# A change to a kernel

A Trainium2 kernel in raw Bass. Each change is traced through the code before it is run; then its result is given, and at the end why.

## The inputs

From the reference program:

~~~python
D_MODEL = 1024
BATCH = 1
SEQ = 512
DEPTH = 1
CHUNK = 64
Q_BLOCK = 128
ROPE_THETA = 10000.0
NORM_EPS = 1e-6
DA_HEADS = 4
DA_QK_DIM = 64
DA_V_DIM = 2 * DA_QK_DIM
DA_WIDTH = DA_HEADS * DA_V_DIM
HG_HEADS = 4
HG_DIM = 128
HG_WIDTH = HG_HEADS * HG_DIM
RW_HEADS = 8
RW_DIM = 64
RW_WIDTH = RW_HEADS * RW_DIM
RW_DECAY_LORA = 64
RW_A_LORA = 64
RW_V_LORA = 32
RW_GATE_LORA = 128
RW_GN_EPS = 64e-5
RW_COLS = (RW_WIDTH, RW_WIDTH, RW_WIDTH, RW_DECAY_LORA, RW_A_LORA, RW_GATE_LORA)
RW_SHIFT_WIDTH = sum(RW_COLS)
RW_SPLIT_IDX = tuple(np.cumsum(RW_COLS)[:-1].tolist())
N_BRANCHES = 3
FFN_HIDDEN = -(-8 * D_MODEL // (3 * 256)) * 256
ADA_WIDTH = 6 * D_MODEL
COL_SIZES = (
    2 * DA_HEADS * DA_QK_DIM, 2 * DA_HEADS * DA_QK_DIM, DA_WIDTH,
    HG_WIDTH, HG_WIDTH, HG_WIDTH, HG_WIDTH,
    RW_SHIFT_WIDTH,
    N_BRANCHES * D_MODEL,
)
IN_COLS = sum(COL_SIZES)
SPLIT_IDX = tuple(np.cumsum(COL_SIZES)[:-1].tolist())
~~~

The reference program's inputs, by name, type and shape:

~~~text
x: float32 [1, 512, 1024]
c: float32 [1, 1024]
positions: int32 [1, 512]
ada_w: float32 [1, 1024, 6144]
ada_b: float32 [1, 6144]
norm_mix_w: float32 [1, 1024]
norm_ffn_w: float32 [1, 1024]
w_in: float32 [1, 1024, 8448]
da_lambda: float32 [1, 4, 64]
da_subln_w: float32 [1, 128]
hg_lb: float32 [1, 512]
hg_norm_w: float32 [1, 128]
rw_mu: float32 [1, 1792]
rw_w0: float32 [1, 512]
rw_w2: float32 [1, 64, 512]
rw_a0: float32 [1, 512]
rw_a2: float32 [1, 64, 512]
rw_g2: float32 [1, 128, 512]
rw_k_k: float32 [1, 512]
rw_k_a: float32 [1, 512]
rw_r_k: float32 [1, 8, 64]
rw_gn_w: float32 [1, 512]
rw_gn_b: float32 [1, 512]
rw_v0: float32 [0, 512]
rw_v1: float32 [0, 512, 32]
rw_v2: float32 [0, 32, 512]
w_branch_a: float32 [1, 512, 1024]
w_branch_b: float32 [1, 512, 1024]
w_branch_c: float32 [1, 512, 1024]
w_out: float32 [1, 1024, 1024]
ffn_w_in: float32 [1, 1024, 5632]
ffn_w_out: float32 [1, 2816, 1024]
final_norm_w: float32 [1024]
~~~

## The kernel

This version passes the check below. Parts that the changes do not touch are left out, as marked.

~~~python
from contextlib import ExitStack
import concourse.bass as bass
from concourse import mybir
F32 = mybir.dt.float32
F32R = mybir.dt.float32r
U8 = mybir.dt.uint8
I32 = mybir.dt.int32
ALU = mybir.AluOpType
ACT = mybir.ActivationFunctionType
AX_X = mybir.AxisListType.X
P = 128
D = 1024
T = 512
KC = D // P
TB = T // P
# ... lines 16 to 23 left out
LEVELS = 7
RW_LEVELS = 6
# ... lines 26 to 33 left out
EARLY = [
    [("rw lora", 2), ("rw kk", 2), ("rw kn", 4)] + [(("rw sums", n), 4) for n in range(3)]
    + [("rw pro", 2)] + [(("rw lev", i), 1) for i in range(1, RW_LEVELS - 1)]
# ... lines 37 to 39 left out
    [(("hg z", 0), 2), (("hg z", 1), 2)] + [(("hg sc", lev), 1) for lev in range(1, LEVELS + 1)]
    + [("hg past", 2), ("hg left", 1)] + [(("hg tok", c), 1) for c in range(TB)] + [("hg ss", 2), ("hg end", 0)],
# ... lines 42 to 73 left out
def panel_stream(w_in, ada_w, wbr, w_out, f_in, f_out):
    def stationary(w, col, kc=KC):
        return w.rearrange("(k p) n -> p k n", p=P)[:, 0:kc, col:col + 256]
    def moving(w, half, col):
        return w.rearrange("(k p) n -> p k n", p=P)[:, 4 * half:4 * half + 4, col:col + 512]
# ... lines 79 to 124 left out
def bank_plan():
# ... lines 126 to 157 left out
    def inverse_start(n):
# ... lines 159 to 161 left out
        for ab in range(2):
            for g in range(2):
                b.add("rw sc", n, ab, g)
# ... lines 165 to 214 left out
    for lev in range(LEVELS):
        for half in range(2):
            b.add("hg sc", lev, half)
# ... lines 218 to 258 left out
        for which in range(2):
# ... lines 260 to 282 left out
def build(nc, x, ada_w, w_in, wba, wbb, wbc, w_out, f_in, f_out, w2, a2, g2,
# ... lines 284 to 286 left out
    with ExitStack() as ctx:
# ... lines 288 to 311 left out
        def at(name, kb, shape, dt=F32):
            n = 2 if dt == U8 else 4
            for extent in shape[1:]:
                n *= extent
            assert kb * 1024 + n <= size, (name, kb + n / 1024, size / 1024)
            return nc.alloc_sbuf_tensor_at(name, shape, dt, offset=base + int(kb * 1024))
# ... lines 318 to 328 left out
        gate_lo = at("gate_lo", 56, [P, T])
        bonus = at("bonus", 58, [8, T])
        lora_w = at("lora_w", 60, [P, 2, T])
        lora_in = at("lora_in", 64, [P, T])
        u_prev = at("u_prev", 66, [P, 2, T + 1])
        decay = at("decay", 72, [P, 4, T])
        shifted = at("shifted", 80, [P, 32, 65])
        cum = at("cum", 88.125, [P, 4, T])
        squares = at("squares", 0, [P, 4, T])
        kfac = at("kfac", 8, [P, 4, T])
        restart = at("restart", 8, [P, T])
        AR = at("AR", 0, [P, 4, 8, 2, 64])
        BK = at("BK", 72, [P, 4, 8, 2, 64])
        X = at("X", 16, [P, 8, 64])
        LX = at("LX", 18, [P, 8, 64])
        XT = [at("XT0", 20, [P, 8, 64]), at("XT1", 22, [P, 8, 64])]
        UV = [[at(f"UV{p}{ab}", 24 + 4 * p + 2 * ab, [P, T]) for ab in range(2)] for p in range(2)]
        SC = [[at(f"SC{p}{ab}", 40 + 8 * p + 4 * ab, [P, 8, P]) for ab in range(2)] for p in range(2)]
        KBtok = [at(f"KBtok{ab}", 88.25 + 2 * ab, [P, T]) for ab in range(2)]
        rhs_u = at("rhs_u", 92.25, [P, 2, 256])
        M = at("M", 94.25, [P, 4, 64])
        epi = at("epi", 48, [P, 4, T])
        epi2 = at("epi2", 72, [P, 4, T])
        ob_hi = at("ob_hi", 16, [P, 4, T], F32R)
        ob_lo = at("ob_lo", 24, [P, 4, T], F32R)
        Z = at("Z", 40, [P, 4, T])
        Hb = at("Hb", 24, [P, 4, T])
        Hq = at("Hq", 32, [P, 4, T])
        Hg = at("Hg", 16, [P, 4, T])
        Hk = at("Hk", 48, [P, 4, T])
        Hv = at("Hv", 56, [P, TB, T])
# ... lines 360 to 366 stand in the diff
        oa_hi = at("oa_hi", 32, [P, 4, T], F32R)
        oa_lo = at("oa_lo", 40, [P, 4, T], F32R)
        qk = at("qk", 48, [P, 2, 4, T])
        v_tok = at("v_tok", 64, [P, TB, T])
        cos_sin = at("cos_sin", 92, [P, 2, T])
        rot = at("rot", 76, [P, 4, T])
        prob = at("prob", 72, [P, 3, 2, T])
        probT = [at("probT0", 84, [P, T]), at("probT1", 90, [P, T])]
        turns = at("turns", 70, [P, T])
        pos_i = at("pos_i", 70, [P, T], I32)
        ang = at("ang", 64, [P, 3, T])
        att = at("att", 86, [P, T])
        att2 = at("att2", 88, [P, T])
        lam_in = at("lam_in", 95.25, [P, 256])
        sg = [at("sg0", 0, [P, 3, 2, T])[:, :, :, :], at("sg1", 48, [P, 3, 2, T])[:, :, :, :]]
        sg += [nc.alloc_sbuf_tensor_at(f"sg{2 + n}", [P, 3, 2, T], F32, offset=place)[:, :, :, :] for n, place in enumerate(h_place)]
        br = [at("br0", 12, [P, 2, T])[:, :, :], at("br1", 72, [P, 2, T])[:, :, :]]
        br += [nc.alloc_sbuf_tensor_at(f"br{2 + n}", [P, 2, T], F32, offset=place + 12 * 1024)[:, :, :]
               for n, place in enumerate(h_place)]
        mg_hi = at("mg_hi", 60, [P, KC, T], F32R)
        mg_lo = at("mg_lo", 76, [P, KC, T], F32R)
        mg = at("mg", 92, [P, 2, T])
        spare_hi = at("spare_hi", 36, [P, 2048], F32R)
        spare_lo = at("spare_lo", 44, [P, 2048], F32R)
        x1 = at("x1", 0, [P, TB, D])
        x1_norm = at("x1_norm", 16, [P, TB, D])
        h_tmp2 = at("h_tmp2", 32, [P, 2, T])
        hid = at("hid", 16, [P, FFN // P, T])
        d_hi = at("d_hi", 60, [P, 4, T], F32R)
        d_lo = at("d_lo", 68, [P, 4, T], F32R)
        f_tmp = at("f_tmp", 76, [P, 2, T])
# ... lines 398 to 401 left out
        bank_free = [ctx.enter_context(nc.semaphore(f"bank{b}_free")) for b in range(BANKS)]
        raw_loaded = [ctx.enter_context(nc.semaphore(f"raw{s}_loaded")) for s in range(RAW)]
        def sem(name):
            return ctx.enter_context(nc.semaphore(name))
        s_act_step = sem("act_step")
        s_ada_step = sem("ada_step")
        s_angles = sem("angles")
        s_c_act = sem("c_act")
        s_constants_in = sem("constants_in")
        s_cos_sin = sem("cos_sin")
        s_d_hi = sem("d_hi")
        s_d_lo = sem("d_lo")
        s_da_hi = sem("da_hi")
        s_da_lo = sem("da_lo")
        s_da_out = sem("da_out")
        s_da_p = sem("da_p")
        s_da_rstd = sem("da_rstd")
        s_da_sq = sem("da_sq")
        s_down_k = sem("down_k")
        s_dve_step = sem("dve_step")
        s_ffn_sig = sem("ffn_sig")
        s_rms = sem("rms")
        s_rstd = sem("rstd")
        s_final_weight_in = sem("final_weight_in")
        s_gate_bias_in = sem("gate_bias_in")
        s_gmul = sem("gmul")
        s_h_hi = sem("h_hi")
        s_h_lo = sem("h_lo")
        s_hg_e_b = sem("hg_e_b")
        s_hg_e_last = sem("hg_e_last")
# ... lines 432 to 438 stand in the diff
        s_hg_q_b = sem("hg_q_b")
        s_hg_state = sem("hg_state")
        s_hg_lev = sem("hg_lev")
        s_hg_ln = sem("hg_ln")
        s_hg_ls_less_z = sem("hg_ls_less_z")
        s_hg_out = sem("hg_out")
        s_hg_rel = sem("hg_rel")
        s_hg_rstd = sem("hg_rstd")
        s_hg_split = sem("hg_split")
        s_hg_sq = sem("hg_sq")
        s_lam_dot = sem("lam_dot")
        s_lam_exp = sem("lam_exp")
        s_lambda_in = sem("lambda_in")
        s_lora_in = sem("lora_in")
        s_masks = sem("masks")
        s_masks_in = sem("masks_in")
        s_max = sem("max")
        s_merged = sem("merged")
        s_mg_hi = sem("mg_hi")
        s_mg_sum = sem("mg_sum")
        s_normed = sem("normed")
        s_panel_hi = sem("panel_hi")
        s_panel_taken = sem("panel_taken")
        s_panel_used = sem("panel_used")
        s_positions_in = sem("positions_in")
        s_roped = sem("roped")
        s_rw_e_bk = sem("rw_e_bk")
        s_rw_e_r = sem("rw_e_r")
        s_rw_factor = sem("rw_factor")
        s_rw_recip = sem("rw_recip")
# ... lines 469 to 498 left out
        def up(semaphore):
            counts[semaphore.name] = counts.get(semaphore.name, 0) + 1
            return counts[semaphore.name]
        def bank_of(*use):
            return psum[plan.of[use][0]]
        def full(*use):
            bank, k = plan.of[use]
            return bank_full[bank], k + 1
# ... lines 507 to 548 left out
        SS, RSTD, OM_MU, OM_KA, BLAST, HLAST, MX, RS, LR, NLAM, SUBW, NB, SUM, FAC = (
            0, 4, 8, 22, 42, 74, 90, 96, 98, 100, 101, 104, 110, 116)
        def col(k, n=1):
            return small[:, k:k + n]
        def blk16(k):
            return small[:, k:k + 16]
        HALF = (slice(0, 64), slice(64, 128))
# ... lines 556 to 560 left out
        def halves(tile, s):
            return tile[:, :, :].rearrange("p a (n s) -> p (a n) s", s=2 * s)
# ... lines 563 to 576 left out
        def _(pool):
            for tb in range(TB):
                pool.dma_start(x_in[:, tb, :], x[tb * P:tb * P + P, :]).then_inc(s_x_in[tb], 16)
            pool.wait_ge(s_panel_taken, 7)
            pool.dma_start(lev_f32[:, :, :], levels.rearrange("p (l c) -> p l c", c=64)).then_inc(s_masks_in, 16)
            def gate_bias(g):
                pool.dma_start(gate_row[:, g, :], gate_b[3 * D * g + 2 * D:3 * D * g + 3 * D].rearrange(
                    "(a n) -> a n", a=1).to_broadcast([P, D])).then_inc(s_gate_bias_in, 16)
            gate_bias(0)
            pool.dma_start(lora_w[0:64, 0, :], w2).then_inc(s_lora_in, 16)
            pool.dma_start(lora_w[64:128, 0, :], a2).then_inc(s_lora_in, 16)
            pool.dma_start(lora_w[:, 1, :], g2).then_inc(s_lora_in, 16)
            pool.wait_ge(s_masks_in, 16)
            nc.gpsimd.tensor_copy(lev64[:, :, :], lev_f32[:, :, :]).then_inc(s_masks, 1)
            pool.wait_ge(s_masks, up(s_masks))
            pool.wait_ge(s_rw_state, 1)
            pool.dma_start(pos_i[:, :], positions.rearrange("(a n) -> a n", a=1).to_broadcast([P, T])
                           ).then_inc(s_positions_in, 16)
            pool.dma_start(lam_in[:, :], lam.rearrange("(a n) -> a n", a=1).to_broadcast([P, 256])
                           ).then_inc(s_lambda_in, 16)
            def reload(dst, u, n, arrived):
                pool.wait_ge(*spilled(u + n - 2))
                pool.wait_ge(*spilled(u + n - 1))
                pool.dma_start(dst, early_out[u:u + n].rearrange("u p t -> p u t")).then_inc(arrived, 16)
            for c in range(PAIRS):
                if c >= 2:
                    pool.wait_ge(*full("rw o", c - 2))
                for ab in range(2):
                    nc.gpsimd.memset(UV[c % 2][ab][HALF[1 - ab], :], 0.0).then_inc(s_rw_zero, 1)
                    pool.wait_ge(s_rw_zero, up(s_rw_zero))
            pool.wait_ge(*full("rw o", PAIRS - 1))
            reload(Z[:, :, :], E_Z, 4, s_z_in)
# ... lines 609 to 615 stand in the diff
                if ready:
                    pool.wait_ge(*full(*ready))
                reload(br[j], E_RW + 2 * j, 2, s_branch_in[j])
                reload(sg[j].rearrange("p g m t -> p (g m) t"), e_gates(j), 6, s_gates_in[j])
            gate_bias(1)
            pool.wait_ge(s_mg_sum, 2)
            pool.dma_start(x1[:, :, :], x.rearrange("(b p) d -> p b d", p=P)).then_inc(s_x_again, 16)
            pool.wait_ge(s_x1_ready, 2 * TB)
            pool.dma_start(final_row[:, :], final_w.rearrange("(a n) -> a n", a=1).to_broadcast([P, D])
                           ).then_inc(s_final_weight_in, 16)
            for tb in range(TB):
                pool.wait_ge(s_y_ready, tb + 1)
                pool.dma_start(out[tb * P:tb * P + P, :], y[:, tb, :]).then_inc(s_stored, 16)
            pool.wait_ge(s_stored, 16 * TB)
        @block.scalar
        def _(act):
            do = nc.scalar.activation
            split_next = [0]
            def split_hi():
                m = split_next[0]
                split_next[0] += 1
                if m >= len(weights):
                    return
                src = loaded(act, weights[m])
                if freed_by[m] is not None:
                    slot_released(act, freed_by[m])
                elif m == len(weights) - 1:
                    act.wait_ge(*full("ffn", FFN // 256 - 1, 1, 1))
                do(hi_slots[slots[m]][:, 0:src.shape[1]], src, ACT.Copy).then_inc(s_panel_hi, 1)
                act.wait_ge(s_panel_hi, up(s_panel_hi))
            evicted = [0]
# ... lines 647 to 660 left out
            def norm(k, tb, src, dst):
# ... lines 662 to 665 left out
                do(dst[:, tb, :], src[:, tb, :], ACT.Square, accum_out=col(SS + tb)).then_inc(s_act_step, 1)
                act.wait_ge(s_act_step, up(s_act_step))
                do(col(RSTD + tb), col(SS + tb), ACT.Sqrt, scale=1.0 / D, bias=cst[:, C_EPS:C_EPS + 1])\
# ... lines 669 to 671 left out
                do(dst[:, tb, :], src[:, tb, :], ACT.Copy, scale=col(RSTD + tb)).then_inc(s_normed, 1)
                act.wait_ge(s_normed, up(s_normed))
            def first_h(kc):
# ... lines 675 to 678 left out
                do(h_tmp[:, kc % 2, :], bank_of("h", 0, kc)[:, :], ACT.Identity, scale=gmul[:, 0, kc:kc + 1],
                   bias=ada_cols[:, kc:kc + 1]).then_inc(free_sem("h", 0, kc), 1)
# ... lines 681 to 683 left out
            def second_h(n):
                q, kc = divmod(n, KC)
                if second_by_act(n):
# ... lines 687 to 690 left out
                    do(second_ring(n), bank_of("h", 1, q, kc)[:, 0:256], ACT.Identity, scale=gmul[:, 1, kc:kc + 1],
                       bias=ada_cols[:, 24 + kc:24 + kc + 1]).then_inc(free_sem("h", 1, q, kc), 1)
# ... lines 693 to 704 left out
            for n in range(7):
                split_hi()
                for b in (2 * n, 2 * n + 1):
# ... lines 708 to 713 left out
                    do(u_prev[:, b % 2, 1:T + 1], ps[:, :], ACT.Copy, scale=vc[:, V_MU + b:V_MU + b + 1])\
# ... lines 715 to 722 left out
            for c in range(4):
                act.wait_ge(*full("rw w", c))
                ps = bank_of("rw w", c)
                do(decay[:, c, :], ps[:, :], ACT.Sigmoid, bias=vc[:, V_W0 + c:V_W0 + c + 1]).then_inc(free_sem("rw w", c), 1)
                act.wait_ge(*freed("rw w", c))
            act.wait_ge(s_rw_k_k, 4)
            for c in range(4):
                act.wait_ge(*full("rw a", c))
                ps = bank_of("rw a", c)
                do(B[:, c, :], ps[:, :], ACT.Sigmoid, bias=vc[:, V_A0 + c:V_A0 + c + 1]).then_inc(free_sem("rw a", c), 1)
# ... lines 733 to 741 left out
            do(shifted[:, :, 1:65], chunks(cum), ACT.Exp, scale=-DECAY).then_inc(s_rw_e_r, 1)
            act.wait_ge(s_rw_e_r, up(s_rw_e_r))
            do(col(FAC, 32), chunks(cum)[:, :, 63], ACT.Exp, scale=-DECAY).then_inc(s_rw_factor, 1)
            act.wait_ge(s_rw_factor, up(s_rw_factor))
            do(cum[:, :, :], cum[:, :, :], ACT.Exp, scale=DECAY).then_inc(s_rw_e_bk, 1)
# ... lines 747 to 756 left out
            def take_first(n):
                for g in range(2):
                    act.wait_ge(*full("rw n", n, g))
                    ps = bank_of("rw n", n, g)
                    do(LX[:, 4 * g:4 * g + 4, :], by_chunk(ps[:, 0:256]), ACT.Copy, scale=-1.0)\
# ... lines 762 to 771 left out
            def take_r(c, ab):
                new = HALF[1 - ab]
                for g in range(2):
                    act.wait_ge(*full("rw r", c, ab, g))
                    ps = bank_of("rw r", c, ab, g)
                    do(rhs_u[new, g, :], ps[new, 0:256], ACT.Copy, scale=-1.0).then_inc(free_sem("rw r", c, ab, g), 1)
# ... lines 778 to 791 left out
            for i in range(1, RW_LEVELS):
                take_t(0, i)
                if i < RW_LEVELS - 1:
                    early(("rw lev", i))
            for c in range(PAIRS - 1):
                if c == 2:
                    act.wait_ge(s_lam_dot, 2)
                    do(col(LR, 2), col(LR, 2), ACT.Exp).then_inc(s_lam_exp, 1)
# ... lines 800 to 827 left out
            early(("rw fin", 4))
            take_o(c)
            act.wait_ge(s_angles, 2)
            do(cos_sin[:, :, :], ang[:, 0:2, :], ACT.Sin).then_inc(s_cos_sin, 1)
            act.wait_ge(s_cos_sin, up(s_cos_sin))
            early("rw mean")
            early("rw var")
            act.wait_ge(*freed("rw mean", 3))
            do(chunks(epi), O, ACT.Square).then_inc(s_rw_sq, 1)
            act.wait_ge(s_rw_sq, up(s_rw_sq))
            for c in range(4):
                act.wait_ge(*full("rw var", c))
                ps = bank_of("rw var", c)
                do(epi[:, c, :], ps[:, :], ACT.Ln, scale=1.0 / 64, bias=cst[:, C_GEPS:C_GEPS + 1])\
                    .then_inc(free_sem("rw var", c), 1)
                act.wait_ge(*freed("rw var", c))
            do(epi[:, :, :], epi[:, :, :], ACT.Exp, scale=-0.5).then_inc(s_rw_rstd, 1)
            act.wait_ge(s_rw_rstd, up(s_rw_rstd))
            early("rw g")
            early("rw past")
            act.wait_ge(*freed("rw g", 3))
            do(oc_hi[:, :, :], epi2[:, :, :], ACT.Copy).then_inc(s_rw_hi, 1)
            act.wait_ge(s_rw_hi, up(s_rw_hi))
            early("rw end")
            act.wait_ge(s_rw_split, 1)
            split_hi()
            act.wait_ge(s_z_in, 16)
            do(q_lev[:, :, :], Z[:, :, :], ACT.Abs).then_inc(s_act_step, 1)
            act.wait_ge(s_act_step, up(s_act_step))
            do(q_lev[:, :, :], q_lev[:, :, :], ACT.Exp, scale=-1.0).then_inc(s_act_step, 1)
            act.wait_ge(s_act_step, up(s_act_step))
# ... lines 859 to 865 stand in the diff
                act.wait_ge(*full("hg v", tb))
                ps = bank_of("hg v", tb)
                do(Hv[:, tb, :], ps[:, :], ACT.Copy).then_inc(free_sem("hg v", tb), 1)
                act.wait_ge(*freed("hg v", tb))
            early(("hg z", 0))
            early(("hg z", 1))
            act.wait_ge(s_hg_in, 16)
            do(Hg[:, :, :], Hg[:, :, :], ACT.Silu).then_inc(s_hg_silu, 1)
            act.wait_ge(s_hg_silu, up(s_hg_silu))
            act.wait_ge(s_hg_last, 1)
# ... lines 876 to 898 stand in the diff
                act.wait_ge(s_hg_near, up(s_hg_near))
            do(ST[HALF[1], :, :, 0:64].rearrange("p c h t -> p (c h) t"),
               bcast(cst[HALF[1], C_ONES:C_ONES + 64].unsqueeze(1), 64, 16, 64), ACT.Copy, scale=0.0).then_inc(s_hg_near, 1)
            act.wait_ge(s_hg_near, up(s_hg_near))
            for half in range(2):
                act.wait_ge(*full("hg x", half))
                ps = bank_of("hg x", half)
                do(ST[HALF[0], 2 * half:2 * half + 2, :, 64:128], ps[HALF[0], :].rearrange("p (c h t) -> p c h t", c=2, h=4),
                   ACT.Copy).then_inc(free_sem("hg x", half), 1)
                act.wait_ge(*freed("hg x", half))
            early("hg past")
            early("hg left")
            for c in range(TB - 1):
                act.wait_ge(*full("hg tok", c))
                do(k_tok[:, c, :], bank_of("hg tok", c)[:, :], ACT.Copy).then_inc(free_sem("hg tok", c), 1)
                act.wait_ge(*freed("hg tok", c))
            early(("hg tok", 0))
            early(("hg tok", 1))
            for c in range(TB):
                if c == 2:
                    early(("hg tok", 2))
                act.wait_ge(*full("hg o", c))
                ps = bank_of("hg o", c)
                do(q_lev[:, :, c * P:c * P + P], ps[:, :].rearrange("p (h t) -> p h t", h=4), ACT.Copy)\
                    .then_inc(free_sem("hg o", c), 1)
                act.wait_ge(*freed("hg o", c))
            early(("hg tok", 3))
            do(k_lev[:, :, :], q_lev[:, :, :], ACT.Square).then_inc(s_hg_sq, 1)
            act.wait_ge(s_hg_sq, up(s_hg_sq))
            early("hg ss")
            for h in range(4):
                act.wait_ge(*full("hg ss", h))
                ps = bank_of("hg ss", h)
                do(Z[:, h, :], ps[:, :], ACT.Ln, scale=1.0 / P, bias=cst[:, C_EPS:C_EPS + 1])\
# ... lines 933 to 935 left out
            do(Z[:, :, :], Z[:, :, :], ACT.Exp, scale=-0.5).then_inc(s_hg_rstd, 1)
# ... lines 937 to 948 left out
            for t_ in range(4 * TB + 5):
                n = (t_ % TB + 1) * P
                h = t_ // 4 - 1
                if t_ < 4 * TB:
                    for m in range(2):
# ... lines 954 to 957 left out
                        do(prob[:, t_ % 3, m, 0:n], ps[:, 0:n], ACT.Exp, scale=0.125, bias=col(NB + 2 * (t_ % 3) + m),
                           accum_out=col(SUM + 2 * (t_ % 3) + m)).then_inc(free_sem("da s", t_, m), 1)
# ... lines 960 to 977 left out
                elif h >= 0 and t_ % 4 == 2:
                    act.wait_ge(*full("da ss", h))
                    ps = bank_of("da ss", h)
                    do(att2[:, :], ps[:, :], ACT.Ln, scale=1.0 / P, bias=cst[:, C_EPS:C_EPS + 1])\
                        .then_inc(free_sem("da ss", h), 1)
                    act.wait_ge(*freed("da ss", h))
                    do(att2[:, :], att2[:, :], ACT.Exp, scale=-0.5).then_inc(s_da_rstd, 1)
# ... lines 985 to 1039 left out
            for tb in range(TB):
                act.wait_ge(s_x2_ready, 2 * tb + 2)
                do(y[:, tb, :], x1[:, tb, :], ACT.Square, accum_out=col(SS + tb)).then_inc(s_act_step, 1)
                act.wait_ge(s_act_step, up(s_act_step))
                do(col(RSTD + tb), col(SS + tb), ACT.Sqrt, scale=1.0 / D, bias=cst[:, C_EPS:C_EPS + 1])\
# ... lines 1045 to 1048 left out
        def _(dve):
            v = nc.vector
            stream_next, split_next, taken = [0], [0], [0]
            def tt(out_, a, b, op):
                return v.tensor_tensor(out_, a, b, op)
# ... lines 1054 to 1089 left out
            def take_panel():
# ... lines 1091 to 1098 left out
                tt(lo_slots[slots[m]][:, 0:n], src, hi_slots[slots[m]][:, 0:n].bitcast(F32), ALU.subtract)\
# ... lines 1100 to 1110 left out
            def row_rstd(k, tb):
                dve.wait_ge(s_rms, TB * k + tb + 1)
                v.reciprocal(col(RSTD + tb), col(RSTD + tb)).then_inc(s_rstd, 1)
# ... lines 1114 to 1119 left out
            def first_low(kc):
                dve.wait_ge(s_h_hi, kc + 1)
                tt(hlo[:, kc, :], h_tmp[:, kc % 2, :], hhi[:, kc, :].bitcast(F32), ALU.subtract).then_inc(s_h_lo, 1)
                dve.wait_ge(s_h_lo, up(s_h_lo))
            def second_scaled(n):
                q, kc = divmod(n, KC)
# ... lines 1126 to 1132 left out
            def second_low(n):
                dve.wait_ge(s_h_hi, 8 + n + 1)
                tt(second_half(hlo, n), second_ring(n), second_half(hhi, n).bitcast(F32), ALU.subtract).then_inc(s_h_lo, 1)
# ... lines 1136 to 1140 left out
            ts(col(OM_MU, 14), vc[:, V_MU:V_MU + 14], -1.0, ALU.mult, 1.0, ALU.add).then_inc(s_dve_step, 1)
            dve.wait_ge(s_dve_step, up(s_dve_step))
            ts(col(OM_KA, 4), vc[:, V_KA:V_KA + 4], -1.0, ALU.mult, 1.0, ALU.add).then_inc(s_dve_step, 1)
            dve.wait_ge(s_dve_step, up(s_dve_step))
            ts(col(SUBW), vc[:, V_SUB:V_SUB + 1], 1.0 - LAM_INIT, ALU.mult).then_inc(s_dve_step, 1)
# ... lines 1146 to 1169 left out
            for n in range(7):
                take_panel()
                for b in (2 * n, 2 * n + 1):
# ... lines 1173 to 1176 left out
                    stt(dst, ps[:, :], col(OM_MU + b), u_prev[:, b % 2, 0:T], ALU.mult, ALU.add)\
# ... lines 1178 to 1201 left out
            for c in range(4):
                dve.wait_ge(*freed("rw a", c))
                ts(kfac[:, c, :], B[:, c, :], vc[:, V_KA + c:V_KA + c + 1], ALU.mult, col(OM_KA + c), ALU.add)\
# ... lines 1205 to 1250 left out
            def angles(x_):
# ... lines 1252 to 1263 left out
                ts(turns[:, :], turns[:, :], ROUND, ALU.subtract).then_inc(s_dve_step, 1)
# ... lines 1265 to 1276 left out
            fac = col(FAC, 32).rearrange("p (a c) -> p a c", c=8)
            def begin_inverse(n):
# ... lines 1279 to 1282 left out
                for ab in range(2):
                    for g in range(2):
                        dve.wait_ge(*full("rw sc", n, ab, g))
                        ps = bank_of("rw sc", n, ab, g)
                        mask = cst[:, C_MASK + P * ab:C_MASK + P * ab + P]
                        tt(SC[n % 2][ab][:, 4 * g:4 * g + 4, :], four(ps[:, :]), bcast(mask.unsqueeze(1), P, 4, P), ALU.mult)\
                            .then_inc(free_sem("rw sc", n, ab, g), 1)
                        dve.wait_ge(*freed("rw sc", n, ab, g))
# ... lines 1291 to 1318 left out
            for i in range(1, RW_LEVELS):
                level(0, i)
                if i < RW_LEVELS - 1:
                    early(("rw lev", i))
            for c in range(PAIRS - 1):
# ... lines 1324 to 1326 left out
                elif c == 1:
                    angles(0)
                    dve.wait_ge(s_lambda_in, 16)
                    for x_ in range(2):
# ... lines 1331 to 1333 left out
                        v.reduce_sum(col(LR + x_), pair[:, 0, :], AX_X).then_inc(s_lam_dot, 1)
# ... lines 1335 to 1346 left out
            stt(col(NLAM), col(LR + 1), -LAM_INIT, col(LR), ALU.add, ALU.subtract).then_inc(s_dve_step, 1)
# ... lines 1348 to 1360 left out
                dve.wait_ge(*full("rw mean", c))
                ps = bank_of("rw mean", c)
                stt(o_rows(c), by_chunk(ps[:, :]), -1.0 / 64, o_rows(c), ALU.mult, ALU.add).then_inc(free_sem("rw mean", c), 1)
                dve.wait_ge(*freed("rw mean", c))
            for c in range(4):
                dve.wait_ge(*full("rw bv", c))
                ps = bank_of("rw bv", c)
                tt(epi2[:, c, :], V[:, c, :], ps[:, :], ALU.mult).then_inc(free_sem("rw bv", c), 1)
                dve.wait_ge(*freed("rw bv", c))
            early("rw var")
            dve.wait_ge(s_rw_rstd, 1)
            tt(O, O, chunks(epi), ALU.mult).then_inc(s_dve_step, 1)
            dve.wait_ge(s_dve_step, up(s_dve_step))
            for c in range(4):
                ts(o_rows(c), o_rows(c), vc[:, V_GNW + c:V_GNW + c + 1], ALU.mult, vc[:, V_GNB + c:V_GNB + c + 1], ALU.add)\
                    .then_inc(s_dve_step, 1)
                dve.wait_ge(s_dve_step, up(s_dve_step))
            early("rw g")
            early("rw past")
            tt(O, O, chunks(epi2), ALU.add).then_inc(s_dve_step, 1)
            dve.wait_ge(s_dve_step, up(s_dve_step))
            for c in range(4):
                dve.wait_ge(*full("rw g", c))
                ps = bank_of("rw g", c)
                tt(by_chunk(epi2[:, c, :]), o_rows(c), by_chunk(ps[:, :]), ALU.mult).then_inc(free_sem("rw g", c), 1)
                dve.wait_ge(*freed("rw g", c))
            dve.wait_ge(s_rw_hi, 1)
            tt(oc_lo[:, :, :], epi2[:, :, :], oc_hi[:, :, :].bitcast(F32), ALU.subtract).then_inc(s_rw_split, 1)
            dve.wait_ge(s_rw_split, up(s_rw_split))
            early("rw end")
            take_panel()
# ... lines 1392 to 1398 stand in the diff
            v.memset(again, 1.0).then_inc(s_dve_step, 1)
            dve.wait_ge(s_dve_step, up(s_dve_step))
            v.memset(again.rearrange("p (c t) -> p c t", c=TB)[:, :, 0:1], 0.0).then_inc(s_dve_step, 1)
            dve.wait_ge(s_dve_step, up(s_dve_step))
# ... lines 1403 to 1408 stand in the diff
            v.tensor_copy(blk16(BLAST), blk16(HLAST)).then_inc(s_hg_last, 1)
            dve.wait_ge(s_hg_last, up(s_hg_last))
            v.memset(near[:, :, :, :], 0.0).then_inc(s_dve_step, 1)
            dve.wait_ge(s_dve_step, up(s_dve_step))
            def rel(i):
# ... lines 1414 to 1422 stand in the diff
                for half in range(2):
                    dve.wait_ge(*full("hg sc", lev, half))
                    v.copy_predicated(near[:, 2 * half:2 * half + 2, :, :].rearrange("p c h t -> p (c h) t"), mask,
                                      by_chunk(bank_of("hg sc", lev, half)[:, :])).then_inc(free_sem("hg sc", lev, half), 1)
                    dve.wait_ge(*freed("hg sc", lev, half))
            for i in range(LEVELS):
                s = 1 << i
# ... lines 1430 to 1449 stand in the diff
            early("hg past")
            early("hg left")
            early(("hg tok", 0))
            dve.wait_ge(s_hg_e_last, 1)
            for c in range(TB - 1):
                dve.wait_ge(*full("hg s", c))
                ps = bank_of("hg s", c)
                if c == 0:
                    v.tensor_copy(Hs[:, 1, :, :], four(ps[:, :])).then_inc(free_sem("hg s", c), 1)
                    dve.wait_ge(*freed("hg s", c))
                else:
                    for h in range(4):
                        stt(Hs[:, c + 1, h, :], Hs[:, c, h, :], col(HLAST + TB * h + c), ps[:, h * P:h * P + P], ALU.mult, ALU.add)\
                            .then_inc(free_sem("hg s", c) if h == 3 else s_dve_step, 1)
                        if h < 3:
                            dve.wait_ge(s_dve_step, up(s_dve_step))
                    dve.wait_ge(*freed("hg s", c))
            early(("hg tok", 1))
            early(("hg tok", 2))
            early(("hg tok", TB - 1))
            early("hg ss")
            early("hg end")
            take_panel()
            dve.wait_ge(s_hg_rstd, 1)
            dve.wait_ge(s_hg_silu, 1)
            for h in range(4):
                tt(q_lev[:, h, :], q_lev[:, h, :], Z[:, h, :], ALU.mult).then_inc(s_dve_step, 1)
                dve.wait_ge(s_dve_step, up(s_dve_step))
                stt(q_lev[:, h, :], q_lev[:, h, :], vc[:, V_HGN:V_HGN + 1], Hg[:, h, :], ALU.mult, ALU.mult)\
                    .then_inc(s_hg_out, 1)
                dve.wait_ge(s_hg_out, up(s_hg_out))
            for h in range(4):
                dve.wait_ge(s_hg_hi, h + 1)
                tt(ob_lo[:, h, :], q_lev[:, h, :], ob_hi[:, h, :].bitcast(F32), ALU.subtract)\
# ... lines 1484 to 1496 left out
            for t_ in range(4 * TB + 5):
                if t_ < 4 * TB:
                    n, nb = (t_ % TB + 1) * P, NB + 2 * (t_ % 3)
                    for m in range(2):
                        dve.wait_ge(*full("da s", t_, m))
                        v.reduce_max(col(MX + m), bank_of("da s", t_, m)[:, 0:n], AX_X).then_inc(s_dve_step, 1)
                        dve.wait_ge(s_dve_step, up(s_dve_step))
                        ts(col(nb + m), col(MX + m), -0.125, ALU.mult).then_inc(s_max, 1)
                        dve.wait_ge(s_max, up(s_max))
                if 1 <= t_ <= 4 * TB:
# ... lines 1507 to 1509 left out
                    v.reciprocal(col(RS, 2), col(SUM + 2 * r, 2)).then_inc(s_dve_step, 1)
                    dve.wait_ge(s_dve_step, up(s_dve_step))
                    tt(col(LR), col(RS + 1), col(NLAM), ALU.mult).then_inc(s_dve_step, 1)
                    dve.wait_ge(s_dve_step, up(s_dve_step))
                    p0, p1 = prob[:, r, 0, 0:n], prob[:, r, 1, 0:n]
                    ts(p0, p0, col(RS), ALU.mult).then_inc(s_dve_step, 1)
                    dve.wait_ge(s_dve_step, up(s_dve_step))
                    stt(p0, p1, col(LR), p0, ALU.mult, ALU.add).then_inc(s_da_p, 1)
# ... lines 1518 to 1521 left out
                if h >= 0 and t_ % 4 == 3:
                    dve.wait_ge(s_da_rstd, h + 1)
                    stt(att[:, :], att[:, :], col(SUBW), att2[:, :], ALU.mult, ALU.mult).then_inc(s_da_out, 1)
                    dve.wait_ge(s_da_out, up(s_da_out))
                h = t_ // 4 - 2
                if h >= 0 and t_ % 4 == 0:
                    dve.wait_ge(s_da_hi, h + 1)
                    tt(oa_lo[:, h, :], att[:, :], oa_hi[:, h, :].bitcast(F32), ALU.subtract).then_inc(s_da_lo, 1)
# ... lines 1530 to 1538 left out
            for j in range(4):
# ... lines 1540 to 1557 left out
                for m in range(2):
                    dve.wait_ge(s_mg_hi, 2 * j + m + 1)
                    tt(mg_lo[:, 2 * j + m, :], mg[:, m, :], mg_hi[:, 2 * j + m, :].bitcast(F32), ALU.subtract)\
# ... lines 1561 to 1612 left out
            for j in range(FFN // 256):
                for k in range(2):
                    kk = 2 * j + k
                    dve.wait_ge(s_d_hi, kk + 1)
                    tt(d_lo[:, kk % 4, :], hid[:, kk, :], d_hi[:, kk % 4, :].bitcast(F32), ALU.subtract)\
# ... lines 1618 to 1621 left out
            for tb in range(TB):
# ... lines 1623 to 1631 left out
                stt(y[:, tb, :], x1[:, tb, :], col(RSTD + tb), final_row[:, :], ALU.mult, ALU.mult)\
# ... lines 1633 to 1635 left out
        def _(pe):
# ... lines 1637 to 1670 left out
            def moving_units(xs, uses, between=None, past_block=None):
                tiles = [begin(*u) for u in uses]
                for half in range(2):
                    slot = next_panel()
                    for tb, ps in enumerate(tiles):
                        for k in range(4):
                            kk, cols_ = 4 * half + k, slice(T * k, T * k + T)
                            toks = slice(tb * P, tb * P + P)
                            last = split3(ps[:, :], (xs[0][:, kk, toks], xs[1][:, kk, toks]),
# ... lines 1680 to 1779 left out
            def start_inverse(n):
# ... lines 1781 to 1792 left out
                for ab in range(2):
                    ps = [begin("rw sc", n, ab, g) for g in range(2)]
                    for hl in range(4):
                        for g in range(2):
                            last = mm(ps[g][:, P * hl:P * hl + P], rows64(BK, g, hl, 2 * n + ab), rows64(AR, g, hl, 2 * n + ab))
                            if hl == 3:
                                end(last, "rw sc", n, ab, g)
# ... lines 1800 to 1833 left out
            def read_state(c, ab):
                new, uv, sc = HALF[1 - ab], UV[c % 2][ab], SC[c % 2][ab]
                for g in range(2):
                    pe.wait_ge(*freed("rw sc", c, ab, g))
# ... lines 1838 to 1840 left out
                for g in range(2):
                    for hl in range(4):
                        mm(ps[g][new, 64 * hl:64 * hl + 64], sc[:, 4 * g + hl, 0:64], uv[:, head_cols(hl, g)], hl == 0, False)
# ... lines 1844 to 1886 left out
            for i in range(1, RW_LEVELS):
                level_t(0, i)
                level_p(0, i)
                if i < RW_LEVELS - 1:
                    early(("rw lev", i))
# ... lines 1892 to 1931 left out
            new_values(c, 1)
            late_ada()
            early(("rw fin", 4))
            late_ada()
            pe.wait_ge(*freed("rw u", c, 1))
            out_chunk(c, 1)
            early("rw mean")
            pe.wait_ge(*freed("rw o", PAIRS - 1))
            for c in range(4):
                ps = begin("rw mean", c)
                end(mm(by_chunk(ps[:, :]), pair_ones, o_rows(c)), "rw mean", c)
            for c in range(4):
                ps = begin("rw bv", c)
                end(mm(ps[:, :], cst[0:8, C_SELT + P * c:C_SELT + P * c + P], bonus[:, :]), "rw bv", c)
            early("rw var")
            pe.wait_ge(s_rw_sq, 1)
            for c in range(4):
                ps = begin("rw var", c)
                end(mm(ps[:, :], pair_ones, epi[:, c, :]), "rw var", c)
            pe.wait_ge(s_rw_lora, 2)
            for c in range(4):
                ps = begin("rw g", c)
                end(mm(ps[:, :], lora_w[:, 1, c * P:c * P + P], gate_lo[:, :]), "rw g", c)
            early("rw g")
            early("rw past")
            moving_units(h_in, [("hg v", tb) for tb in range(TB)])
            early(("hg z", 0))
            early(("hg z", 1))
            pe.wait_ge(s_hg_key, 1)
            for lev in range(LEVELS):
# ... lines 1962 to 1967 stand in the diff
                for half in range(2):
                    ps = begin("hg sc", lev, half)
                    for c in range(2):
                        for h in range(4):
                            for ab, rows in enumerate(HALF):
                                toks = slice((4 * half + 2 * c + ab) * 64, (4 * half + 2 * c + ab) * 64 + 64)
                                last = mm(ps[rows, 256 * c + 64 * h:256 * c + 64 * h + 64], k_[:, h, toks], q[:, h, toks])
# ... lines 1975 to 1980 stand in the diff
                    for h in range(4):
                        t0 = (2 * half + c) * P
                        last = mm(ps[HALF[0], 256 * c + 64 * h:256 * c + 64 * h + 64], k_lev[:, h, t0:t0 + 64],
                                  q_lev[:, h, t0 + 64:t0 + P])
# ... lines 1985 to 1991 stand in the diff
                    last = t.transpose(ps[:, h * P:h * P + P], Hk[:, h, c * P:c * P + P], ident)
                end(last, "hg tok", c)
            early(("hg tok", 0))
            for c in range(TB - 1):
                pe.wait_ge(*freed("hg tok", c))
                ps = begin("hg s", c)
                for h in range(4):
                    last = mm(ps[:, h * P:h * P + P], k_tok[:, c, h * P:h * P + P], Hv[:, c, h * P:h * P + P])
                end(last, "hg s", c)
            early(("hg tok", 1))
            pe.wait_ge(s_hg_near, 3)
            for half in range(2):
                pe.wait_ge(*freed("hg x", half))
            pe.wait_ge(s_hg_q_b, 1)
            for c in range(TB):
                if c == 2:
                    early(("hg tok", 2))
                if c:
                    pe.wait_ge(*freed("hg s", c - 1))
                ps = begin("hg o", c)
                for h in range(4):
                    o, v_ = ps[:, h * P:h * P + P], Hv[:, c, h * P:h * P + P]
                    last = mm(o, v_, ST[:, c, h, :], True, c == 0)
                    if c:
                        last = mm(o, Hs[:, c, h, :], Hq[:, h, c * P:c * P + P], False, True)
                end(last, "hg o", c)
            early(("hg tok", 3))
            early("hg ss")
            pe.wait_ge(s_hg_sq, 1)
            for h in range(4):
                ps = begin("hg ss", h)
                end(mm(ps[:, :], ones, k_lev[:, h, :]), "hg ss", h)
# ... lines 2024 to 2033 left out
            def scores(t_):
                h, i = divmod(t_, TB)
# ... lines 2036 to 2044 left out
            for t_ in range(4 * TB + 3):
# ... lines 2046 to 2053 left out
                if 1 <= t_ <= 4 * TB:
                    h, i = divmod(t_ - 1, TB)
# ... lines 2056 to 2076 left out
            for half in range(2):
                slot = next_panel()
                for tb, ps in enumerate(tiles):
                    for k in range(4):
                        kk, cols_, toks = 4 * half + k, slice(T * k, T * k + T), slice(tb * P, tb * P + P)
                        if tb == 0:
                            pe.wait_ge(s_merged, kk + 1)
                        last = split3(ps[:, :], (mg_hi[:, kk, toks], mg_lo[:, kk, toks]),
# ... lines 2085 to 2090 left out
            for tb in range(TB):
# ... lines 2092 to 2094 left out
                for kk in range(KC):
                    slot, cols_, toks = out_slots[kk // 4], slice(T * (kk % 4), T * (kk % 4) + T), slice(tb * P, tb * P + P)
                    last = split3(ps[:, :], (mg_hi[:, kk, toks], mg_lo[:, kk, toks]),
# ... lines 2098 to 2102 left out
            def first_units(q, kcs):
                toks = slice(256 * q, 256 * q + 256)
                for kc in kcs:
                    pe.wait_ge(s_h_lo, 8 + 8 * q + kc + 1)
                    for m, ps in enumerate(first):
                        at_ = slice(256 * kc + P * m, 256 * kc + P * m + P)
                        last = split3(ps[:, toks], (hi_slots[slot][:, at_], lo_slots[slot][:, at_]),
                                      (hhi[:, kc, toks], hlo[:, kc, toks]), kc == 0, kc == KC - 1)
# ... lines 2111 to 2126 left out
            def down(slot, kk, tb, n):
                toks, col0 = slice(tb * P, tb * P + P), D * (kk % 2) + T * n
                return split3(tiles[tb][n][:, :], (d_hi[:, kk % 4, toks], d_lo[:, kk % 4, toks]),
# ... lines 2130 to 2145 left out
def constants():
# ... lines 2147 to 2173 left out
    lev = np.zeros((P, 2 * RW_LEVELS + 1, 64), np.float32)
    i64 = i % 64
    for n in range(RW_LEVELS):
        s = 1 << n
        same = i64[:, None] // (2 * s) == j[None, :] // (2 * s)
        lev[:, 2 * n, :] = same & (i64[:, None] % (2 * s) >= s) & (j[None, :] % (2 * s) < s)
        lev[:, 2 * n + 1, :] = same & (i64[:, None] % (2 * s) < s) & (j[None, :] % (2 * s) >= s)
    lev[:, 2 * RW_LEVELS, :] = i64[:, None] == j[None, :]
    return c, lev.reshape(P, -1)
# ... lines 2183 to 2207 left out
~~~

## The check

Each version is built for the chip and then run in the instruction-level simulator with its race detector on. The run must end, and the outputs must be finite and agree with the reference within bounds. A version can fail by a data race, a semaphore race, a deadlock, NaN or inf, wrong values, a read of memory that it has not written, or a refusal by the build. The simulator fills memory that was never written with NaN and refuses most reads of bytes that still belong to an earlier tile.

## Change 1, to the kernel above

~~~diff
--- before.py
+++ after.py
@@ -360,7 +360,7 @@
         q_lev = at("q_lev", 64, [P, 4, T])
         k_lev = at("k_lev", 72, [P, 4, T])
         ST = at("ST", 80, [P, TB, 4, P])
-        left = at("left", 80, [P, 4, T])
+        U = at("U", 80, [P, 4, T])
         near = at("near", 88, [P, TB, 4, 64])
         Hs = at("Hs", 24, [P, TB, 4, P])
         k_tok = at("k_tok", 72, [P, TB, T])
@@ -432,7 +432,6 @@
         s_hg_e_left = sem("hg_e_left")
         s_hg_e_rel = sem("hg_e_rel")
         s_hg_hi = sem("hg_hi")
-        s_hg_k_left = sem("hg_k_left")
         s_hg_key = sem("hg_key")
         s_hg_last = sem("hg_last")
         s_hg_near = sem("hg_near")
@@ -609,7 +608,7 @@
             reload(Hg[:, :, :], E_HG, 4, s_hg_in)
             pool.wait_ge(*freed("rw bv", 3))
             reload(Hq[:, :, :], E_HQ, 4, s_hq_in)
-            pool.wait_ge(s_hg_k_left, 1)
+            pool.wait_ge(s_hg_e_left, 4 * (TB - 1))
             pool.wait_ge(*full("hg o", TB - 1))
             reload(qk[:, :, :, :].rearrange("p a h t -> p (a h) t"), E_QK, 8, s_qk_in)
             for j, ready in enumerate((("early", E_RW + 7), ("da pt", 4 * TB - 1), ("early", N_EARLY - 1), None)):
@@ -859,7 +858,7 @@
             do(q_lev[:, :, :], q_lev[:, :, :], ACT.Ln, bias=1.0).then_inc(s_hg_ln, 1)
             act.wait_ge(s_hg_ln, up(s_hg_ln))
             act.wait_ge(s_hg_ls_less_z, 1)
-            do(Hk[:, :, :], Hk[:, :, :], ACT.Exp).then_inc(s_hg_key, 1)
+            do(Hk[:, :, :], U[:, :, :], ACT.Exp).then_inc(s_hg_key, 1)
             act.wait_ge(s_hg_key, up(s_hg_key))
             split_hi()
             for tb in range(TB):
@@ -876,23 +875,22 @@
             do(blk16(HLAST), blk16(HLAST), ACT.Exp).then_inc(s_hg_e_last, 1)
             act.wait_ge(s_hg_e_last, up(s_hg_e_last))
             for i in range(LEVELS):
-                z = halves(Z, 1 << i)
+                z, k = halves(Z, 1 << i), halves(k_lev, 1 << i)
                 act.wait_ge(s_hg_rel, 2 * i + 1)
-                do(z[:, :, :1 << i], z[:, :, :1 << i], ACT.Exp).then_inc(s_hg_e_rel, 1)
+                do(z[:, :, 1 << i:], z[:, :, 1 << i:], ACT.Exp).then_inc(s_hg_e_rel, 1)
                 act.wait_ge(s_hg_e_rel, up(s_hg_e_rel))
                 act.wait_ge(s_hg_rel, 2 * i + 2)
-                do(z[:, :, 1 << i:], z[:, :, 1 << i:], ACT.Exp).then_inc(s_hg_e_rel, 1)
+                act.wait_ge(*full("hg sc", i, 1))
+                do(k[:, :, :1 << i], z[:, :, :1 << i], ACT.Exp).then_inc(s_hg_e_rel, 1)
                 act.wait_ge(s_hg_e_rel, up(s_hg_e_rel))
-                for c in range(TB) if i < 4 else ():
+                for h, c in [divmod(n, TB - 1) for n in range(2 * i - 2, 2 * i)] if i else ():
                     toks = slice(c * P, c * P + P)
-                    do(left[:, i, toks], Hb[:, i, toks], ACT.Exp, scale=-1.0, bias=col(BLAST + TB * i + c))\
-                        .then_inc(s_hg_e_left, 1)
+                    do(Hk[:, h, toks], U[:, h, toks], ACT.Exp, bias=col(BLAST + TB * h + c)).then_inc(s_hg_e_left, 1)
                     act.wait_ge(s_hg_e_left, up(s_hg_e_left))
                 early(("hg sc", i + 1))
             act.wait_ge(s_hg_lev, LEVELS)
             do(Z[:, :, :], Hb[:, :, :], ACT.Exp).then_inc(s_hg_e_b, 1)
             act.wait_ge(s_hg_e_b, up(s_hg_e_b))
-            act.wait_ge(s_hg_k_left, 1)
             act.wait_ge(*freed("hg sc", LEVELS - 1, 1))
             for ab, rows in enumerate(HALF):
                 do(ST[rows, :, :, 64 * ab:64 * ab + 64], near[rows, :, :, :], ACT.Copy).then_inc(s_hg_near, 1)
@@ -1392,7 +1390,7 @@
             dve.wait_ge(s_hg_ln, 1)
             stt(k_lev[:, :, :], Z[:, :, :], 0.0, q_lev[:, :, :], ALU.min, ALU.subtract).then_inc(s_dve_step, 1)
             dve.wait_ge(s_dve_step, up(s_dve_step))
-            tt(Hk[:, :, :], k_lev[:, :, :], Z[:, :, :], ALU.subtract).then_inc(s_hg_ls_less_z, 1)
+            tt(U[:, :, :], k_lev[:, :, :], Z[:, :, :], ALU.subtract).then_inc(s_hg_ls_less_z, 1)
             dve.wait_ge(s_hg_ls_less_z, up(s_hg_ls_less_z))
             take_panel()
             again = q_lev[:, 0, :]
@@ -1403,6 +1401,9 @@
             for h in range(4):
                 v.tensor_tensor_scan(Hb[:, h, :], again, k_lev[:, h, :], 0.0, ALU.mult, ALU.add).then_inc(s_dve_step, 1)
                 dve.wait_ge(s_dve_step, up(s_dve_step))
+            dve.wait_ge(s_hg_key, 1)
+            tt(U[:, :, :], U[:, :, :], Hb[:, :, :], ALU.subtract).then_inc(s_dve_step, 1)
+            dve.wait_ge(s_dve_step, up(s_dve_step))
             early(("hg z", 0))
             v.tensor_copy(blk16(HLAST), blocks(Hb)[:, :, P - 1]).then_inc(s_dve_step, 1)
             dve.wait_ge(s_dve_step, up(s_dve_step))
@@ -1414,9 +1415,11 @@
                 s = 1 << i
                 hb, z = halves(Hb, s), halves(Z, s)
                 middle = bcast(hb[:, :, s - 1:s], P, 1024 // s, s)
-                tt(z[:, :, :s], middle, hb[:, :, :s], ALU.subtract).then_inc(s_hg_rel, 1)
+                tt(z[:, :, s:], hb[:, :, s:], middle, ALU.subtract).then_inc(s_hg_rel, 1)
                 dve.wait_ge(s_hg_rel, up(s_hg_rel))
-                tt(z[:, :, s:], hb[:, :, s:], middle, ALU.subtract).then_inc(s_hg_rel, 1)
+                if i:
+                    dve.wait_ge(s_hg_e_rel, 2 * i)
+                tt(z[:, :, :s], middle, halves(U, s)[:, :, :s], ALU.add).then_inc(s_hg_rel, 1)
                 dve.wait_ge(s_hg_rel, up(s_hg_rel))
             def gather(lev, row):
                 mask = bcast(lev64[:, row, :].unsqueeze(1), P, 8, 64)
@@ -1430,20 +1433,13 @@
                 rel(i)
                 if i == 0:
                     early(("hg z", 1))
-                    dve.wait_ge(s_hg_key, 1)
                 gather(i, 2 * (i - 1) + 1 if i else 2 * RW_LEVELS)
-                z, q, k = halves(Z, s), halves(Hq, s), halves(Hk, s)
+                z, q = halves(Z, s), halves(Hq, s)
                 dve.wait_ge(s_hg_e_rel, 2 * i + 1)
-                tt(halves(k_lev, s)[:, :, :s], k[:, :, :s], z[:, :, :s], ALU.mult).then_inc(s_dve_step, 1)
-                dve.wait_ge(s_dve_step, up(s_dve_step))
-                dve.wait_ge(s_hg_e_rel, 2 * i + 2)
                 dve.wait_ge(s_hq_in, 16)
                 tt(halves(q_lev, s)[:, :, s:], q[:, :, s:], z[:, :, s:], ALU.mult).then_inc(s_hg_lev, 1)
                 dve.wait_ge(s_hg_lev, up(s_hg_lev))
                 early(("hg sc", i + 1))
-            dve.wait_ge(s_hg_e_left, 16)
-            tt(Hk[:, :, :], Hk[:, :, :], left[:, :, :], ALU.mult).then_inc(s_hg_k_left, 1)
-            dve.wait_ge(s_hg_k_left, up(s_hg_k_left))
             dve.wait_ge(s_hg_e_b, 1)
             tt(Hq[:, :, :], Hq[:, :, :], Z[:, :, :], ALU.mult).then_inc(s_hg_q_b, 1)
             dve.wait_ge(s_hg_q_b, up(s_hg_q_b))
@@ -1962,6 +1958,7 @@
                 if lev:
                     early(("hg sc", lev))
                     pe.wait_ge(s_hg_lev, lev)
+                    pe.wait_ge(s_hg_e_rel, 2 * lev)
                 else:
                     pe.wait_ge(s_hq_in, 16)
                 q, k_ = (q_lev, k_lev) if lev else (Hq, Hk)
@@ -1975,6 +1972,7 @@
                     end(last, "hg sc", lev, half)
             early(("hg sc", LEVELS))
             pe.wait_ge(s_hg_lev, LEVELS)
+            pe.wait_ge(s_hg_e_rel, 2 * LEVELS)
             for half in range(2):
                 ps = begin("hg x", half)
                 for c in range(2):
@@ -1985,7 +1983,7 @@
                 end(last, "hg x", half)
             early("hg past")
             early("hg left")
-            pe.wait_ge(s_hg_k_left, 1)
+            pe.wait_ge(s_hg_e_left, 4 * (TB - 1))
             for c in range(TB - 1):
                 ps = begin("hg tok", c)
                 for h in range(4):
~~~

### Trace

1. The hunks in order:
   - `left` becomes `U`, at 80 KiB with the same shape.
   - `s_hg_k_left` is dropped.
   - Pool waits `s_hg_e_left` 12 before the qk reload.
   - ACT computes `Hk = Exp(U)`.
   - In the level loop, ACT exponentiates Z's second half in place, then writes `k_lev` from Z's first half after a `full("hg sc", i, 1)` wait. It also writes `Hk` blocks from U for i ≥ 1. One wait before the ST copies goes.
   - DVE writes U, then U minus Hb after `s_hg_key`.
   - `rel` swaps its halves, adds U, and has a wait between the halves.
   - The DVE level body loses the k product, the key wait, the even `s_hg_e_rel` wait and the final Hk product.
   - PE gains `s_hg_e_rel` waits of 2*lev and 14, and waits `s_hg_e_left` 12 before the transposes.

2. Space. U holds 4*512*4 = 8192 bytes, so it spans 80 to 88. `near` holds 4 KiB and spans 88 to 92; `k_lev` spans 72 to 80. `ST` also spans 80 to 88. Earlier holders of 80 to 88 are `BK` (72 to 88) and `shifted`. Their use ends with the last pair, and DVE consumes "rw mean", which follows `freed("rw o", PAIRS - 1)` on PE, before it writes U. No printed DMA touches 80 to 88 here.

3. Who writes U and Hk first? DVE writes U and increments `s_hg_ls_less_z`; ACT waits for 1 and then writes Hk. Hk shares 48 to 56 with `epi`, whose last DVE read precedes that increment. DVE rewrites U only after `s_hg_key` 1, so ACT's read is finished. ACT reaches the key with no need of later DVE work. No cycle forms there.

4. Algebra. U starts as log sigmoid(z) - z, whose exponential is the old key. After the subtraction it is log k - b. `middle + U` is log k + middle - b, and its exponential equals the old product. For the block left-overs, `Exp(U + BLAST)` equals k*exp(last - b). BLAST is copied from HLAST before HLAST is exponentiated, and ACT waited `s_hg_last`. The results stay finite. Stale halves of `k_lev` hold finite log values or older levels, and `copy_predicated` masks them as it did.

5. Count of Hk blocks. i=1 gives n=0,1: (0,0),(0,1). i=3 gives n=4,5: (1,1),(1,2). i=6 gives n=10,11: (3,1),(3,2). The total is 12 = 4*(TB-1), which matches both waits. The transposes use c=0..2 only, so block 3 is not needed.

6. Can ACT overwrite Hk while PE reads it for level 0? At i=0 ACT waits `full("hg sc", 0, 1)`. The Trainium skill's tensor engine page says that matmuls complete in program order, so half 0 is done as well. The first Hk write is at i=1. Closed by that wait.

7. `k_lev` write after read. Level i overwrites what PE reads in `"hg sc", i`; the new full wait covers it. The scan's reads precede `s_hg_rel` 2. For read after write, PE lev 1 waits `s_hg_e_rel` 2, lev 6 waits 12 and "hg x" waits 14. All match ACT's two increments per level.

8. Deadlock. At i=0 ACT needs PE's level 0 scores, which need `early(("hg z", 1))`. DVE calls its share after `rel(0)`, which has no ACT wait, and ACT has already called its own. At i=3 PE needs `s_hg_lev` 3, `s_hg_e_rel` 6 and banks freed by DVE's gather(0). DVE in `rel(3)` waits `s_hg_e_rel` 6, which ACT gives at level 2 after `full("hg sc", 2, 1)`. Each dependency points backwards. The last trip, i=6, is the same with 12.

9. Z hazards. At level i-1 ACT reads Z's first half into `k_lev` and then posts `s_hg_e_rel` 2i. Is DVE's first write of `rel(i)`, `tt(z[:, :, s:], ...)`, ordered after that read? The printed wait `dve.wait_ge(s_hg_e_rel, 2 * i)` stands after this write. For i=1 (s=2) the write covers positions 2 and 3 of each 4, and ACT at level 0 reads positions 0 and 2. Position 2 overlaps. For i=6 (s=64) the write covers 64 to 127, and ACT read 64 to 95 of them. DVE's last direct wait was only 2i-1, so an indirect order is needed.

10. Between the two stands DVE's `early(("hg sc", i))`, and ACT's `early(("hg sc", i))` follows the `s_hg_e_rel` 2i increment. EARLY gives each of levels 1 to 7 a count of 1. The early work consumes weight panels: ACT makes the high part in `split_hi` with `s_panel_hi`, and DVE's `take_panel` subtracts that high part from the source. The explicit calls pair up on both queues: one after "rw end", one after the key or `s_hg_ls_less_z`, then both z entries. If the early helpers follow the same pairing, DVE's call must wait for the panel ACT splits after its exponential, so DVE reaches `rel(i)` only after 2i. Both helper bodies and the starting counts are left out, so this order is likely and not proved. If ACT runs a panel ahead, the overlap is open.

11. The second `rel` half is closed directly by the wait for 2i. DVE's own read of Z's second half ended at its `s_hg_lev` wait, and ACT's in-place exponential at 2i-1.

12. `q_lev` is rewritten after `gather(i)` waits both full halves, so PE's reads are over. DVE's read of Z's second half is backed by `s_hg_e_rel` 2i+1, now the second-half exponential, which matches the swapped order.

13. Tail. ACT's `Z = Exp(Hb)` follows `s_hg_lev` 7. ST overwrites U after ACT's own reads, and DVE's last U read precedes `s_hg_rel` 14. `Hs` overlaps Hb (24 to 32), and DVE has waited `s_hg_e_b`. `k_tok` overlaps `k_lev`, and PE's "hg x" precedes "hg tok" in order. The qk reload waits `full("hg o", 3)`, after all Hk and Hv reads.

14. Operands: the SBUF activations use a [P,1] bias, and the 3-D shapes match on both sides. GpSimd touches none of this in PSUM.

15. Forecast: counts, values and waits agree. The riskiest access is DVE's second-half write of Z in `rel(i)` against ACT's first-half read at level i-1. The only line likely to order it is the panel handshake inside `early(("hg sc", i))`. A pass is the more likely result, with a data race on Z as the main alternative.

Verdict before the run: it passes the check (chance of passing: 62 in 100).

### Result

The version failed with a data race.

~~~text
RaceCondition: Single-core race (core 0)
WRITE(Z_93) without proper synchronization with prior op READ(Z_93) which is Activation instruction #233, but this WRITE is only synchronized with Activation instructions through #232.
Prior Instruction I-1151 : ACT Activation wait:S[bank3_full]>=41 out=[dt.float32@k_lev_100_set:[[2048, 128], [4, 512], [1, 2]]] in=[dt.float32@Z_93_set:[[2048, 128], [4, 512], [1, 2]], 0, 1, 0] func=ActivationFunctionType.Exp  update:S[hg_e_rel]++1
Current Instruction I-3254 : DVE TensorTensor wait:S[hg_lev]>=2 out=[dt.float32@Z_93_set+4:[[2048, 128], [8, 256], [1, 4]]] in=[dt.float32@Hb_94_set+4:[[2048, 128], [8, 256], [1, 4]], dt.float32@Hb_94_set+3:[[2048, 128], [8, 256], [0, 4]]] op=AluOpType.subtract  update:S[hg_rel]++1
~~~

## Trying a fix

Steps 9 and 10 left this open. The WRITE, I-3254, is the first `tt` of `rel(2)`; the READ, I-1151, ACT #233, is level 1's `k_lev` exponential. DVE is synchronized only through #232, so `s_hg_e_rel` 4 must be waited for before that `tt`.

~~~diff
--- before.py
+++ after.py
@@ -1416,8 +1416,8 @@
                 hb, z = halves(Hb, s), halves(Z, s)
                 middle = bcast(hb[:, :, s - 1:s], P, 1024 // s, s)
+                if i:
+                    dve.wait_ge(s_hg_e_rel, 2 * i)
                 tt(z[:, :, s:], hb[:, :, s:], middle, ALU.subtract).then_inc(s_hg_rel, 1)
                 dve.wait_ge(s_hg_rel, up(s_hg_rel))
-                if i:
-                    dve.wait_ge(s_hg_e_rel, 2 * i)
                 tt(z[:, :, :s], middle, halves(U, s)[:, :, :s], ALU.add).then_inc(s_hg_rel, 1)
                 dve.wait_ge(s_hg_rel, up(s_hg_rel))
~~~

Moved ahead of both writes, the wait for 2*i covers both of ACT's level i-1 exponentials, at every level. No count changes. No cycle forms: ACT's second exponential needs `full("hg sc", i - 1, 1)`, which `gather(i - 1)` has already waited for, and `s_hg_rel` 2*i from `rel(i - 1)`. The main risk is a second fault in the later `Hk`, `ST` or reload hand-overs, hidden until now; those waits trace through, so a pass is likely. Chance of passing: 88 in 100.

The patched version passed the check.

The pass confirms the diagnosis in the simulator, though the patched version was not run on a chip. It is a true cure: both Z writes of `rel(i)` now come after ACT's level i-1 exponentials. The second-half write gives up any overlap with the `k_lev` exponential. A wait for `2 * i + 2` at the end of DVE's level body, before `early(("hg sc", i + 1))`, is another place. The feared second fault did not show.

## Why change 1 failed

The deciding rule comes from the code: bytes may be rewritten only when the other engine's read of them is ordered before the write, by a direct wait or by a shown chain of waits.

The old level body waited `s_hg_e_rel` for `2 * i + 2` before its query product, which covered both exponentials. The change removed that wait.

A chip is exposed too. The Trainium skill's architecture page says that engines run independently and that unsynchronized access to the same memory is a real hazard. A late ACT would take the exponential of overwritten arguments.

The trace in hindsight. Step 9 found the right buffer, write and missing count: "DVE's last direct wait was only 2i-1". Step 10 then leaned on "DVE's call must wait for the panel ACT splits after its exponential". It called this order likely and not proved, and kept the overlap open if ACT runs a panel ahead. The run shows that the helper did not give the order between level 1 and `rel(2)`.

Step 15's "counts, values and waits agree" did not hold for the waits. It did name a data race on Z as the main alternative, yet gave a pass 62 in 100. Step 11 is correct, but it closes only the second write. The trips tried in step 9 were i=1 and i=6; the reported trip is i=2, with the same missing direct wait. The patched version no longer rests this order on the left-out helpers.

To carry over. When a change removes or moves a wait on a shared buffer, or reorders its writes, check that the other engine's last read is ordered before the first overlapping write. Do not let a helper for other work stand in for that order unless its own waits are shown to give it.
